# A change to a kernel

A Trainium2 kernel in raw Bass. Each change is traced through the code before it is run; then its result is given, and at the end why.

## The inputs

From the reference program:

~~~python
D_MODEL = 1024
BATCH = 1
SEQ = 256
DEPTH = 2
N_HEADS = 8
N_KV_HEADS = 2
HEAD_DIM = 64
ATTN_WIDTH = N_HEADS * HEAD_DIM
KV_WIDTH = N_KV_HEADS * HEAD_DIM
WINDOW = 128
ROT_DIM = HEAD_DIM // 4
ROPE_THETA = 500000.0
HGRN_HEADS = 4
HGRN_HEAD_DIM = 128
HGRN_WIDTH = HGRN_HEADS * HGRN_HEAD_DIM
CHUNK = 64
NORM_EPS = 1e-6
MASK_VALUE = -1e30
SPLITS = (ATTN_WIDTH, KV_WIDTH, KV_WIDTH, ATTN_WIDTH,
          HGRN_WIDTH, HGRN_WIDTH, HGRN_WIDTH, HGRN_WIDTH,
          D_MODEL, D_MODEL)
IN_WIDTH = 2 * ATTN_WIDTH + 2 * KV_WIDTH + 4 * HGRN_WIDTH + 2 * D_MODEL
DEPTH_2 = 1
N_ATT_HEADS = 8
ATT_WIDTH = N_ATT_HEADS * HEAD_DIM
Q_BLOCK = 128
CONV_WIDTH = 512
CONV_K = 3
N_GROUPS = 4
EXPERTS_PER_GROUP = 4
N_EXPERTS = N_GROUPS * EXPERTS_PER_GROUP
TOP_K_IN_GROUP = 2
D_EXPERT = 256
PLE_DIM = 256
EPS = 1e-6
NEG_INF = -1e30
PROJ_SIZES = (ATT_WIDTH, ATT_WIDTH, ATT_WIDTH, N_ATT_HEADS,
              CONV_WIDTH, CONV_WIDTH, CONV_WIDTH, D_MODEL, D_MODEL)
def setup_inputs(seed=0):
    out = dict(first_inputs(seed))
    for name, value in second_inputs(seed + 1).items():
        if name != "x":
            out[name + "_2"] = value
    return out
def setup_inputs(seed=0):
    import zlib
    import numpy as np
    out = dict(_drawn_inputs(seed))
    spreads = {}
    factors = {'attn_sinks': 8.0,
     'lb_logits': 6.515,
     'q_norm_g_2': 3.968,
     'k_norm_g_2': 4.785,
     'b_rg_2': 3.176,
     'b_re_2': 21.435,
     'ple_norm_g_2': 6.364}
    for name, (base, spread) in spreads.items():
        noise = np.random.default_rng([zlib.crc32(name.encode()), seed]).standard_normal(out[name].shape)
        drawn = base * np.exp(spread * noise) if base else spread * noise
        out[name] = __import__('jax').numpy.asarray(drawn.astype(out[name].dtype))
    for name, factor in factors.items():
        out[name] = (out[name] * factor).astype(out[name].dtype)
    return out
~~~

## The kernel

This version passes the check below. Parts that the changes do not touch are left out, as marked.

~~~python
from contextlib import ExitStack
import numpy as np
import concourse.bass as bass
from concourse import mybir
F32 = mybir.dt.float32
F32R = mybir.dt.float32r
I32 = mybir.dt.int32
U8 = mybir.dt.uint8
ALU = mybir.AluOpType
ACT = mybir.ActivationFunctionType
AX = mybir.AxisListType.X
P = 128
TT = 2
D = 1024
HEAD = 64
KT = D // P
W = 512
RING = 3
# ... lines 19 to 45 left out
STEPS = 16
def step_tiles():
    out = []
    for s in range(STEPS):
        out += [("up0", s), ("up1", s)]
        if s >= 2:
            out.append(("down", s - 2))
    return out + [("down", STEPS - 2), ("down", STEPS - 1)]
EXPERT_TILES = step_tiles()
# ... lines 55 to 60 stand in the diff
    return t - RING if t < TM + RING else None if t == TM + RING else t - RING - 1
def loads_of(t):
    return sum(slot(u) == slot(t) for u in range(t + 1))
# ... lines 64 to 105 left out
def build(nc, A, out):
    ctx = ExitStack()
    with ctx:
# ... lines 109 to 144 left out
        ident = sb("ident", [P, P])
# ... lines 146 to 156 left out
        ones = sb("ones", [P, P])
# ... lines 158 to 161 left out
        hst = sb("hst", [P, 32])
# ... lines 163 to 171 left out
        one = sb("one", [P, 4])
# ... lines 173 to 215 left out
        tri = sc128[:, 0:256]
# ... lines 217 to 224 left out
        pl, pg = pl_t, pg_t
# ... lines 226 to 245 left out
        ghot, unequal = part(790, TT, 4), part(800, 4)
        shifted, exps_ = part(450, 40), part(490, 40)
        sq_a, sq_b, is_at = part(534, 4, 4), part(550, 4, 4), part(566, 4, 4)
        by_size, minus_at, order, before = part(582, 4), part(586, 4), part(590, 4), part(594, 4)
        at_group, pairs = part(804, 4, 4), part(820, 4, 2)
        slot_of_g, slot_of, share = part(598, TT, 4), part(606, TT), part(608, TT, 4)
        full, full2, four, at_hot = part(616, TT, 4, 4), part(648, TT, 4, 4), part(680, TT, 4), part(688, TT, 4)
        weights, slots = part(696, TT, 17), part(730, 2, 17)
        slot_id, group_id = part(764, 2), part(766, 4)
        below = part(774, 4, 4)
        mm = [ctx.enter_context(nc.psum_tensor(f"mm{i}", [P, 1024], F32)) for i in range(2)]
        aux = [ctx.enter_context(nc.psum_tensor(f"aux{i}", [P, 1024], F32)) for i in range(2)]
        raw_loaded = [sem(f"raw_loaded{i}") for i in range(RING + 1)]
        hi_split, lo_split, tile_done = sem("hi_split"), sem("lo_split"), sem("tile_done")
        mm_free = [sem(f"mm_free{i}") for i in range(2)]
        aux_ready = [sem(f"aux_ready{i}") for i in range(2)]
        aux_free = [sem(f"aux_free{i}") for i in range(2)]
        in_norm_w, in_rows, in_pos, in_sinks, in_small, in_fw, in_p = (
            sem(n) for n in ("in_norm_w", "in_rows", "in_pos", "in_sinks", "in_small", "in_fw", "in_p"))
        in_x = [sem(f"in_x{h}") for h in range(2)]
        x_ready, std_ready = sem("x_ready"), sem("std_ready")
        hT_hi_ready, hT_lo_ready = sem("hT_hi_ready"), sem("hT_lo_ready")
        names = ("ident_ready", "iota_ready", "amask_ready", "cols_ready", "setup_pe", "lb_in", "lb_exp",
# ... lines 269 to 271 left out
                 "qk_ready", "v_ready", "qT_ready", "kT_ready", "S_ready", "p_ready", "sinkexp_in",
                 "sinkexp_ready", "pT_ready", "z_ready", "g_ready", "gate_in", "gate_ready", "osq_ready", "oss_ready",
                 "ostd_ready", "b_ready", "bT_hi_ready", "bT_lo_ready", "a_ready", "aT_hi_ready", "aT_lo_ready",
# ... lines 275 to 285 stand in the diff
        def tile_width(tile):
            return tile[2] * tile[4]
        rows = [("norm_w", A["norm_w"].rearrange("l (k c) -> (l k) c", c=P)),
# ... lines 289 to 296 left out
        def load_rows(engine, some, loaded):
            for name, src in some:
                a = COL_AT[name]
                dst = colrows[a:a + COL_COUNT[name], :]
                if src.shape[1] < P:
                    dst = dst.rearrange("r (two c) -> r two c", two=2)
                    src = src.unsqueeze(1).broadcast_to([1, 2, HEAD])
                engine.dma_start(dst, src).then_inc(loaded, 16)
        def load_x(engine, h):
            c = slice(h * W, (h + 1) * W)
# ... lines 307 to 310 left out
        def _(sp):
            def load(t, halves, sofar):
                sp.wait_ge(lo_split, sofar + 1)
                sp.sem_inc(S["load_begun"], 1)
                (dst, src), second = halves
                if t % NT1 == 0:
                    sp.dma_start(dst, src).then_inc(S["half_loaded"], 16)
                    sp.sem_inc(raw_loaded[slot(t)], 16)
                else:
                    sp.dma_start(dst, src).then_inc(raw_loaded[slot(t)], 16)
                sp.dma_start(*second).then_inc(raw_loaded[slot(t)], 16)
            def halves(t, tile, layer=None):
                matrix, k0, nk, col, width = tile
                w = A[matrix] if layer is None else A[matrix][layer]
                src = w[k0 * P:(k0 + nk) * P, col:col + width].rearrange("(k p) n -> p k n", p=P)
                dst = raws[slot(t)][:, 0:nk * width].rearrange("p (k n) -> p k n", n=width)
                return [(dst[:, 0:nk // 2], src[:, 0:nk // 2]), (dst[:, nk // 2:nk], src[:, nk // 2:nk])]
            def load_late(t, halves_):
                if slot_before(t) is not None:
                    sp.wait_ge(lo_split, RING + slot_before(t) + 1)
                else:
                    sp.wait_ge(S["router_ready"], 1)
                for dst, src in halves_:
                    sp.dma_start(dst, src).then_inc(raw_loaded[slot(t)], 16)
            def expert_halves(t, e, part):
                if part == "down":
                    src = A["w_down_2"][e].rearrange("(p k) n -> p (k n)", k=2)
# ... lines 338 to 349 left out
            for h in range(2):
                sp.dma_start(f_bias[64 * h:64 * h + 8, :], A["b_f_2"].unsqueeze(1)).then_inc(S["f_bias_in"], 16)
            for a, n, src in ((8, 4, A["b_rg_2"]), (12, 16, A["b_re_2"])):
                sp.dma_start(bias[:, a:a + n], src.partition_broadcast(P)).then_inc(in_small, 16)
            sp.dma_start(wf[:], A["w_in_2"][:, 1536:1544].rearrange("(k p) n -> p k n", p=P)).then_inc(in_small, 16)
            sp.dma_start(wr[:, :, 0:4], A["w_rg_2"].rearrange("(k p) n -> p k n", p=P)).then_inc(in_small, 16)
            sp.dma_start(wr[:, :, 4:20], A["w_re_2"].rearrange("(k p) n -> p k n", p=P)).then_inc(in_small, 16)
            for i in range(NT2):
                load(T2 + i, halves(T2 + i, B2_TILES[i]), T2 + i)
                if i == 0:
                    sp.wait_ge(hT_lo_ready, 4 * KT)
                    sp.dma_start(fw, A["final_norm_w"].partition_broadcast(P)).then_inc(in_fw, 16)
                if i == 1:
                    sp.wait_ge(S["b_ready"], 2)
                    sp.dma_start(p_tok, A["p_2"].rearrange("(t p) n -> p t n", p=P)).then_inc(in_p, 16)
            src = A["w_ple_2"].rearrange("(k p) n -> p k n", p=P)
            dst = raws[slot(TM)].rearrange("p (k n) -> p k n", n=D)
            load_late(TM, [(dst[:, k], src[:, k]) for k in range(2)])
            sp.wait_ge(S["order_ready"], 1)
            first = []
            for key in EXPERT_TILES:
                kind, s = key
                t = AT_TILE[key]
                if kind == "up0" and s < 4:
                    first.append(sp.value_load(order_i[:, s:s + 1], min_val=0, max_val=3))
                part = {"up0": 0, "up1": 1, "down": "down"}[kind]
# ... lines 376 to 396 stand in the diff
            def step(ins):
                angle_count[0] += 1
                ins.then_inc(S["angle_chain"], 1)
                pool.wait_ge(S["angle_chain"], angle_count[0])
            def rope_angles():
# ... lines 402 to 408 left out
                step(pool.tensor_scalar(rope_t[:, 1], rope_t[:, 1], 12582912.0, None, ALU.add))
# ... lines 410 to 416 left out
                step(pool.tensor_scalar(rope_t[:, 4], rope_t[:, 0], np.pi / 2, None, ALU.add))
# ... lines 418 to 422 left out
            pool.memset(ident[:], 0.0).then_inc(S["pool_chain"], 1)
# ... lines 424 to 444 left out
            pool.dma_start(ffn_gain[:], A["ffn_norm_g_2"].rearrange("(p k) -> p k", k=KT)).then_inc(S["ffn_gain_in"], 16)
# ... lines 446 to 450 left out
            pool.memset(tri, 1.0).then_inc(S["pool_chain"], 1)
# ... lines 452 to 456 left out
            pool.affine_select(out=sel3, in_=sel3, compare_op=ALU.not_equal, fill=-1.0, base=-64,
                               pattern=[[-1, 8], [0, P]], channel_multiplier=1).then_inc(S["selneg_ready"], 1)
            pool.affine_select(out=tri[:, 0:P], in_=tri[:, 0:P], compare_op=ALU.is_ge, fill=0.0, base=0,
                               pattern=[[1, P]], channel_multiplier=-1).then_inc(S["tri_ready"], 1)
# ... lines 461 to 467 left out
            pool.tensor_tensor(pairs, at_group[:, :, 0:2], at_group[:, :, 2:4], ALU.add).then_inc(S["order_chain"], 1)
            pool.wait_ge(S["order_chain"], 2)
            pool.tensor_tensor(order, pairs[:, :, 0], pairs[:, :, 1], ALU.add).then_inc(S["order_chain"], 1)
            pool.wait_ge(S["order_chain"], 3)
            pool.tensor_copy(order_i, order[0:1, :]).then_inc(S["order_ready"], 1)
        @block.tensor
        def _(pe):
# ... lines 475 to 478 left out
            def products(dst, lhs, k, tt, rhs, start, stop):
                a_hi = lhs[0][:, k, tt * P:(tt + 1) * P]
                a_lo = lhs[1][:, k, tt * P:(tt + 1) * P]
                pe.matmul(dst, a_hi, rhs[0], start=start, stop=False, skip_group_check=True)
                pe.matmul(dst, a_hi, rhs[1], start=False, stop=False, skip_group_check=True)
                return pe.matmul(dst, a_lo, rhs[0], start=False, stop=stop, skip_group_check=True)
            def tile_parts(t, n, width=2048):
                return [w[slot(t)][:, 0:width].rearrange("p (k n) -> p k n", n=n) for w in (his, los)]
            def use_tile(t, sofar, body, n, width=2048, first_half=None):
                if first_half is None:
                    pe.wait_ge(lo_split, sofar + (RING + 1))
                body(tile_parts(t, n, width)).then_inc(tile_done, 1)
            def products_T(dst, w, k, c, acts, start, stop):
                cs = slice(c * P, (c + 1) * P)
# ... lines 493 to 495 left out
            def first_products(dst, w, acts, acts_wait, first_half):
                pe.wait_ge(S["half_hi"], first_half)
                for k in range(2):
                    acts_wait(k)
                    for c in range(4):
                        cs = slice(c * P, (c + 1) * P)
# ... lines 502 to 509 left out
            def group_T(tiles, first, sofar, acts, turn, acts_wait=None, between=None, mid=None, first_half=None):
                pair, value = turn
                pe.wait_ge(mm_free[pair], value)
                for j in range(len(tiles)):
                    def body(parts):
# ... lines 515 to 533 left out
            def group(tiles, first, sofar, lhs, turn, lhs_wait=None, between=None, mid=None, in_aux=False, first_half=None):
# ... lines 535 to 537 left out
                for j, tile in enumerate(tiles):
# ... lines 539 to 541 left out
                    def body(parts):
# ... lines 543 to 565 left out
            def transposes(turn, blocks):
                ps = begin(turn)
# ... lines 568 to 574 left out
            def spread_r(turn, n):
                pe.wait_ge(S["diag_ready"], n)
                ps = begin(turn)
# ... lines 578 to 580 left out
            hT, aT, bT = (hT_hi, hT_lo), (aT_hi, aT_lo), (bT_hi, bT_lo)
# ... lines 582 to 585 left out
            def score_unit(turn, u, qpart, kpart, bias2):
                ps = begin(turn)
# ... lines 588 to 600 left out
            def pv(turn, u, n, vpart):
                pe.wait_ge(S["pT_ready"], n * 3 + (u + 1))
                ps = begin(turn)
# ... lines 604 to 624 left out
            with pe.Fori(0, 2) as L:
                def job(name):
                    return AUX1.turn(name, L)
                def level(j):
                    name = f"L{j}"
                    pe.wait_ge(S["W_ready"], level_count(j, L))
                    ps = begin(job(name))
# ... lines 632 to 642 left out
                def hgrn_out():
# ... lines 644 to 646 left out
                    ps = begin(job("OH"))
# ... lines 648 to 721 left out
            def forget_logits():
                pe.wait_ge(S["wf_lo_ready"], 1)
                ps = begin(job("FL"))[:, 0:256]
# ... lines 725 to 735 left out
            def scores2(u):
                if u == 0:
# ... lines 738 to 740 left out
                    pe.wait_ge(S["selneg_ready"], 1)
# ... lines 742 to 780 left out
            for i, name in enumerate(("o0", "o1")):
                group(B2_TILES[t:t + 2], T2 + t, T2 + t, hT, MM2.turn(name), hT_part(5) if i == 0 else None,
# ... lines 783 to 785 left out
            def router(half):
                pe.wait_ge(S["xT_ready"], 4 * half + 4)
                if half == 0:
                    pe.wait_ge(in_small, 16 * 5)
                for tt in range(TT):
                    for k in range(4 * half, 4 * half + 4):
                        last = pe.matmul(logits_at[:, tt * W:tt * W + 20], xT[:, k, tt * P:(tt + 1) * P], wr[:, k, :],
                                         start=k == 0, stop=k == KT - 1, skip_group_check=True)
                if half == 1:
                    last.then_inc(S["router_ready"], 1)
# ... lines 796 to 806 stand in the diff
                for tt in range(TT):
                    last = products(mm[c][:, tt * W:(tt + 1) * W], aT, 2 + k, tt,
                                    [q[:, k, c * W:(c + 1) * W] for q in tile_parts(TM, D)], k == 0, k == 1)
# ... lines 810 to 819 left out
            ple(1, 1).then_inc(tile_done, 1)
            pe.wait_ge(S["pick_ready"], 2)
            pe.wait_ge(S["x_hi_ready"], 2)
            pe.wait_ge(S["x_lo_ready"], 2)
            for h in range(2):
                pe.wait_ge(S["ple_taken"], h + 1)
                for i, (x_part, tt) in enumerate(((x_hi, 0), (x_hi, 1), (x_lo, 0), (x_lo, 1))):
# ... lines 827 to 832 left out
            def slot_products():
                pe.wait_ge(S["slot_diag_ready"], 1)
# ... lines 835 to 846 left out
            def up(s, part):
# ... lines 848 to 856 left out
                for k in range(4):
                    if s == 0:
                        pe.wait_ge(hT_lo_ready, 6 * KT + 4 * part + k + 1)
                        if k < 3:
                            pe.wait_ge(S["quarter_lo"], 3 * part + k + 1)
# ... lines 862 to 865 left out
                    for w in WINDOWS[s % 4]:
# ... lines 867 to 870 left out
                        last = pe.matmul(dst, a_lo, q[0][:, k], start=False, stop=part == 1 and k == 3,
                                         skip_group_check=True)
                last.then_inc(tile_done, 1)
# ... lines 874 to 882 left out
            def down(s):
# ... lines 884 to 886 left out
                parts = tile_parts(t, D)
# ... lines 888 to 894 left out
                last.then_inc(tile_done, 1)
            for s in range(STEPS):
# ... lines 897 to 900 left out
                if s >= 2:
                    down(s - 2)
            hidden_T(STEPS - 1)
            down(STEPS - 2)
            down(STEPS - 1)
            for w in range(2):
                for c in range(2):
                    bank = aux[0] if c == 0 else mm[0]
# ... lines 909 to 912 left out
                    for tt in range(TT):
                        for i, y in enumerate((y_hi[w], y_lo[w])):
                            last = pe.matmul(bank[:, tt * W:(tt + 1) * W], pick_T[:, w, tt * P:(tt + 1) * P],
                                             y[:, c * W:(c + 1) * W], start=w == 0 and i == 0, stop=w == 1 and i == 1,
                                             skip_group_check=True)
# ... lines 918 to 927 stand in the diff
                for j in range(2):
                    t = TG + 2 * c + j
                    def body(parts):
                        for k in range(4):
                            if c == 0:
                                pe.wait_ge(hT_lo_ready, 7 * KT + 4 * j + k + 1)
                            for tt in range(TT):
                                last = products(bank[:, tt * W:(tt + 1) * W], hT, 4 * j + k, tt, [q[:, k, :] for q in parts],
# ... lines 936 to 946 stand in the diff
        @block.scalar
        def _(act):
            act.sem_inc(hi_split, RING)
            load_rows(act, rows[:1], in_norm_w)
            act.wait_ge(S["consts_ready"], 1)
            act.activation(hst[:, 31:32], one[:, 1:2], ACT.Copy)
            chain = [0]
            def link(ins):
                chain[0] += 1
                ins.then_inc(S["act_chain"], 1)
                act.wait_ge(S["act_chain"], chain[0])
            def release(ins, free, value, event):
                ins.then_inc(free, 1)
                act.wait_ge(free, value + 1)
                act.sem_inc(event, 1)
            def hi(t, width, sofar, loads):
                act.wait_ge(raw_loaded[slot(t)], loads)
                act.wait_ge(tile_done, sofar + 1)
                act.activation(w_hi[:, slot(t), 0:width], raw[:, slot(t), 0:width], ACT.Copy).then_inc(hi_split, 1)
            def hi_in_halves(t, sofar, loads, n):
                act.wait_ge(S["half_loaded"], n * 16 + 16)
                act.wait_ge(tile_done, sofar + 1)
                act.activation(w_hi[:, slot(t), 0:1024], raw[:, slot(t), 0:1024], ACT.Copy).then_inc(S["half_hi"], 1)
                act.wait_ge(raw_loaded[slot(t)], loads)
                act.activation(w_hi[:, slot(t), 1024:2048], raw[:, slot(t), 1024:2048], ACT.Copy).then_inc(hi_split, 1)
            def squares(h, halves):
                if halves is not None:
                    act.wait_ge(x_ready, halves)
                for tt in range(TT):
                    ins = act.activation(E[0][:, tt * W:(tt + 1) * W], x[:, tt, h * W:(h + 1) * W], ACT.Square,
                                         accum_out=st[:, 2 * h + tt:2 * h + tt + 1])
                link(ins)
                if h == 0:
                    link(act.activation(st[:, 4:6], st[:, 0:2], ACT.Identity, bias=one[:, 0:1], scale=1.0 / D))
            def root():
                for tt in range(TT):
                    ins = act.activation(st[:, 6 + tt:7 + tt], st[:, 2 + tt:3 + tt], ACT.Sqrt, bias=st[:, 4 + tt:5 + tt],
                                         scale=1.0 / D)
                ins.then_inc(std_ready, 1)
            def split_T(turn, h, gains, use):
                pair, value = turn
                act.wait_ge(aux_ready[pair], value)
                for k in range(4):
                    act.activation(hT_hi[:, 4 * h + k, :], aux[pair][:, k * 256:(k + 1) * 256], ACT.Copy,
                                   scale=gains[:, 4 * h + k:4 * h + k + 1]).then_inc(hT_hi_ready, 1)
            def exps(u, n, n_heads):
                act.wait_ge(S["S_ready"], n * 3 + (u + 1))
                w = 1024 // n_heads
                for i in range(n_heads):
                    src = s_ring[:, u % 2, i * w:(i + 1) * w]
# ... lines 997 to 1012 left out
            with act.Fori(0, 2) as L:
# ... lines 1014 to 1059 left out
                def kv_out():
                    pair, value = MM1.turn("kv", L)
                    act.wait_ge(S["k_taken"], L + 1)
                    for tt in range(TT):
                        ins = act.activation(v_sb[:, tt, :], mm[pair][:, tt * W + P:tt * W + 2 * P], ACT.Copy,
                                             scale=r[:, tt:tt + 1])
# ... lines 1066 to 1087 left out
                def b_split():
                    pair, value = AUX1.turn("BT", L)
                    act.wait_ge(aux_ready[pair], value)
                    act.activation(bT_hi[:, :, :].rearrange("p a b -> p (a b)"), aux[pair][:, :], ACT.Copy,
                                   scale=lcols[:, 8:9]).then_inc(S["bT_hi_ready"], 1)
# ... lines 1093 to 1163 left out
            def head_norm(i, name):
# ... lines 1165 to 1167 left out
                for tt in range(TT):
                    ins = act.activation(E[0][:, tt * W:(tt + 1) * W], mm[pair][:, tt * W:(tt + 1) * W], ACT.Square,
                                         scale=r[:, tt:tt + 1])
# ... lines 1171 to 1202 left out
            def hi_late(t):
                act.wait_ge(raw_loaded[slot(t)], 32 * loads_of(t))
                if slot_before(t) is not None:
                    act.wait_ge(tile_done, RING + slot_before(t) + 1)
# ... lines 1207 to 1209 left out
            def router_in(h):
                pair, value = AUX2.turn("R%d" % h)
                act.wait_ge(aux_ready[pair], value)
                for k in (0, 1):
                    act.activation(xT[:, 4 * h + k, :], aux[pair][:, k * 256:(k + 1) * 256], ACT.Copy,
                                   scale=gains_of("ffn_norm")[:, 4 * h + k:4 * h + k + 1]).then_inc(S["xT_ready"], 1)
            def root_table():
                act.activation(hst[:, 31:32], one[:, 1:2], ACT.Sqrt)
            def x_high(h):
                act.wait_ge(x_ready, 7 + h)
# ... lines 1220 to 1234 left out
            for c in range(2):
                if c == 0:
                    act.wait_ge(S["ple_done"], 1)
                else:
                    act.wait_ge(tile_done, TM + RING + 1)
                act.activation(pl[:, :, c * W:(c + 1) * W], mm[c][:, :].rearrange("p (t n) -> p t n", t=TT), ACT.Copy
                               ).then_inc(S["ple_taken"], 1)
            act.wait_ge(S["pick_ready"], 2)
            for tt in range(TT):
                ins = act.activation(diag[:, tt, :], ident[:], ACT.Copy, scale=slot_of[:, tt:tt + 1])
            ins.then_inc(S["slot_diag_ready"], 1)
            act.wait_ge(S["ffn_gain_in"], 16)
            def high_quarter(t, k):
                ins = act.activation(quarter(his[slot(t)], k), quarter(raws[slot(t)], k), ACT.Copy)
                ins.then_inc(S["quarter_hi"] if k < 3 else hi_split, 1)
            for h in range(2):
# ... lines 1251 to 1257 stand in the diff
                    act.activation(hT_hi[:, 4 * h + k, :], mm[h][:, k * 256:(k + 1) * 256], ACT.Copy,
                                   scale=ffn_gain[:, 4 * h + k:4 * h + k + 1]).then_inc(hT_hi_ready, 1)
            act.wait_ge(raw_loaded[slot(TM + 2)], 32 * loads_of(TM + 2))
# ... lines 1261 to 1266 stand in the diff
            def silu(s):
                act.wait_ge(tile_done, RING + AT_TILE["up1", s] + 1)
                for w in WINDOWS[s % 4]:
                    src = aux[0][:, w * W:w * W + 256] if s % 4 == 0 else aux[s % 2][:, 0:256]
                    ins = act.activation(sil[:, s % 2, w, :], src, ACT.Silu, scale=slots[:, w, 16:17])
                ins.then_inc(S["sil_ready"], 1)
            def eT_part(t, s):
                if s % 4 == 0:
                    return t[:, 0:2, :].rearrange("p a b -> p (a b)"), aux[1][:, W:2 * W]
                c = slice(0, P) if s % 4 == 1 else slice(P, 2 * P)
                return t[:, 0:2, c], aux[1][:, W:2 * W].rearrange("p (a b) -> p a b", a=2)[:, :, c]
            def eT_high(s):
                act.wait_ge(S["eT_ready"], s + 1)
                dst, src = eT_part(bT_hi if s % 2 else aT_hi, s)
                act.activation(dst, src, ACT.Copy).then_inc(S["eT_hi_ready"], 1)
            for s in range(STEPS):
                hi_late(AT_TILE["up0", s] + RING + 1)
                if s >= 1:
# ... lines 1285 to 1293 stand in the diff
            hi_late(TG + 2)
            act.wait_ge(tile_done, RING + AT_TILE["down", 15] + 1)
            for c in range(2):
# ... lines 1297 to 1319 stand in the diff
            def link(ins):
                chain[0] += 1
                ins.then_inc(S["dve_chain"], 1)
                dve.wait_ge(S["dve_chain"], chain[0])
            def release(ins, free, value, event=None):
                ins.then_inc(free, 1)
                dve.wait_ge(free, value + 1)
                if event is not None:
                    dve.sem_inc(event, 1)
            def tt_(out_, a, b, op):
                return dve.tensor_tensor(out_, a, b, op)
# ... lines 1331 to 1337 left out
            def hold(ins):
                setup_count[0] += 1
                ins.then_inc(S["setup_chain"], 1)
                dve.wait_ge(S["setup_chain"], setup_count[0])
# ... lines 1342 to 1355 left out
            dve.sem_inc(lo_split, RING)
# ... lines 1357 to 1360 left out
            def low_in_halves(t, sofar, n):
                dve.wait_ge(S["half_hi"], n + 1)
                tt_(w_lo[:, slot(t), 0:1024], raw[:, slot(t), 0:1024], w_hi[:, slot(t), 0:1024].bitcast(F32), ALU.subtract
                    ).then_inc(S["half_lo"], 1)
# ... lines 1365 to 1369 left out
            dve.sem_inc(S["consts_ready"], 1)
# ... lines 1371 to 1378 left out
            dve.sem_inc(S["gain_now"], 1)
# ... lines 1380 to 1417 left out
            def softmax_in(u, n, turn, sinks):
# ... lines 1419 to 1425 left out
                src = aux[pair][:, :].rearrange("p (h k) -> p h k", h=nh)
# ... lines 1427 to 1470 left out
            def add_x(turn, done, c, banks=mm, free=mm_free):
                pair, value = turn
                dve.wait_ge(tile_done, done)
                cs = slice(c * W, (c + 1) * W)
# ... lines 1475 to 1515 left out
            with dve.Fori(0, 2) as L:
# ... lines 1517 to 1586 left out
                def level_factors(j):
# ... lines 1588 to 1590 left out
                    def half(t, i):
# ... lines 1592 to 1597 left out
                    dve.sem_inc(S["level_seen"], 1)
# ... lines 1599 to 1797 left out
            steps = {
# ... lines 1799 to 1814 left out
                28: [lambda: add_x(MM2.turn("o1"), LAST2["o1"] + RING + 1, 1), lambda: dve.sem_inc(x_ready, 1)],
# ... lines 1816 to 1830 left out
            def constants():
                dve.wait_ge(S["iota_done"], 2)
# ... lines 1833 to 1846 left out
            def split_low(t):
                dve.wait_ge(hi_split, t + RING + 1)
                tt_(los[slot(t)], raws[slot(t)], his[slot(t)].bitcast(F32), ALU.subtract).then_inc(lo_split, 1)
# ... lines 1850 to 1859 left out
            for tt in range(TT):
                ins = dve.scalar_tensor_tensor(out=logits[:, tt, :], in0=aux[AUX2.turn("R0")[0]][:, tt * W:tt * W + 20],
                                               scalar=r[:, tt:tt + 1], in1=bias[:, 8:28], op0=ALU.mult, op1=ALU.add)
            link(ins)
            fives = logits.rearrange("p t (s f) -> p (t s) f", f=4)
            def places(rows, picked, over_, level_, counted_, hot_):
# ... lines 1866 to 1871 left out
                link(tt_(over_, over_, level_, ALU.add))
                link(dve.tensor_reduce(counted_, over_, AX, ALU.add))
                link(ts_(hot_, counted_, picked, ALU.is_lt))
            places(logits[:, :, 0:4], 1.0, full, full2, at_hot, ghot)
            dve.sem_inc(S["ghot_ready"], 1)
# ... lines 1877 to 1883 stand in the diff
            of_h = unequal.unsqueeze(1).broadcast_to([P, 4, 4])
            link(tt_(sq_a, of_h, of_g, ALU.is_gt))
            link(dve.tensor_reduce(by_size, sq_a, AX, ALU.add))
            tt_(is_at, by_size.unsqueeze(1).broadcast_to([P, 4, 4]), group_id.unsqueeze(2).broadcast_to([P, 4, 4]), ALU.is_equal
                ).then_inc(S["at_ready"], 1)
            link(dve.scalar_tensor_tensor(out=minus_at, in0=by_size, scalar=0.0, in1=by_size, op0=ALU.is_equal, op1=ALU.add))
            link(dve.scalar_tensor_tensor(out=minus_at, in0=by_size, scalar=1.0, in1=minus_at, op0=ALU.is_equal,
                                          op1=ALU.subtract))
            at_h = minus_at.unsqueeze(1).broadcast_to([P, 4, 4])
# ... lines 1893 to 1899 stand in the diff
            for tt in range(TT):
                ts_(pick[:, tt, :], iota1[:], slot_of[:, tt:tt + 1], ALU.is_equal).then_inc(S["pick_ready"], 1)
# ... lines 1902 to 1909 left out
            def expert_weights():
                by_expert = taken.rearrange("p (t s) f -> p t s f", t=TT)[:, :, 1:5, :]
                sums = top.rearrange("p (t s) -> p t s", t=TT)
                link(dve.tensor_reduce(top, taken, AX, ALU.add))
                link(dve.tensor_reduce(sums[:, :, 0], ex.rearrange("p (t s) f -> p t s f", t=TT)[:, :, 0, :], AX, ALU.add))
                link(dve.reciprocal(top, top))
                link(tt_(share, ghot, sums[:, :, 0:1].broadcast_to([P, TT, 4]), ALU.mult))
# ... lines 1917 to 1919 left out
                dve.wait_ge(S["at_ready"], 1)
# ... lines 1921 to 1939 left out
            def low_quarter(t, k):
                if k < 3:
                    dve.wait_ge(S["quarter_hi"], 3 * (t - TM - 1) + k + 1)
                else:
                    dve.wait_ge(hi_split, t + RING + 1)
                tt_(quarter(los[slot(t)], k), quarter(raws[slot(t)], k), quarter(his[slot(t)], k).bitcast(F32), ALU.subtract
                    ).then_inc(S["quarter_lo"] if k < 3 else lo_split, 1)
# ... lines 1947 to 1960 left out
            dve.sem_inc(S["slots_taken"], 1)
            split_low(TM + 4)
            def hidden(s):
                dve.wait_ge(S["sil_ready"], s + 1)
                for w in WINDOWS[s % 4]:
                    src = aux[0][:, w * W + 256:(w + 1) * W] if s % 4 == 0 else aux[s % 2][:, 256:W]
# ... lines 1967 to 1972 left out
            def eT_part(t, s):
                if s % 4 == 0:
                    return t[:, 0:2, :].rearrange("p a b -> p (a b)"), aux[1][:, W:2 * W]
                c = slice(0, P) if s % 4 == 1 else slice(P, 2 * P)
                return t[:, 0:2, c], aux[1][:, W:2 * W].rearrange("p (a b) -> p a b", a=2)[:, :, c]
            def eT_rest(s):
                dve.wait_ge(S["eT_hi_ready"], s + 1)
                lo_, hi_ = (bT_lo, bT_hi) if s % 2 else (aT_lo, aT_hi)
                dst, src = eT_part(lo_, s)
                tt_(dst, src, eT_part(hi_, s)[0].bitcast(F32), ALU.subtract).then_inc(S["eT_lo_ready"], 1)
            def y_low(w, c):
                cs = slice(c * W, (c + 1) * W)
                dve.wait_ge(S["y_hi_ready"], 2 * w + c + 1)
                tt_(y_lo[w][:, cs], mm[w][:, cs], y_hi[w][:, cs].bitcast(F32), ALU.subtract).then_inc(S["y_lo_ready"], 1)
            for s in range(STEPS):
                split_low(AT_TILE["up0", s] + RING + 1)
                if s >= 1:
# ... lines 1990 to 2009 stand in the diff
                for k in range(4):
                    kk = 4 * h + k
                    if k % 2 == 0:
                        dve.wait_ge(hT_hi_ready, 7 * KT + kk + 2)
# ... lines 2014 to 2024 stand in the diff
    return (0, 8, 12)[u]
def kernel(**inputs):
# ... lines 2027 to 2041 left out
~~~

## The check

Each version is built for the chip and then run in the instruction-level simulator with its race detector on. The run must end, and the outputs must be finite and agree with the reference within bounds. A version can fail by a data race, a semaphore race, a deadlock, NaN or inf, wrong values, a read of memory that it has not written, or a refusal by the build. The simulator fills memory that was never written with NaN and refuses most reads of bytes that still belong to an earlier tile.

## Change 1, to the kernel above

~~~diff
--- before.py
+++ after.py
@@ -55,6 +55,8 @@
 AT_TILE = {key: TM + 1 + i for i, key in enumerate(EXPERT_TILES)}
 TG = TM + 1 + len(EXPERT_TILES)
 WINDOWS = [(0, 1), (0,), (1,), (1,)]
+LAST_PIECES = [(0, 0, W), (1, 0, W // 2), (1, W // 2, W)]
+OUT_PIECES = [(tt, 0, W) for tt in range(TT)] + [(tt, W + a, W + b) for tt, a, b in LAST_PIECES]
 def slot(t):
     return t % RING if t < TM + RING else RING if t == TM + RING else slot(t - RING - 1)
 def slot_before(t):
@@ -275,11 +277,11 @@
                  "wf_zero", "wf_hi_ready", "wf_lo_ready", "f_bias_in", "f_abs", "f_exp", "cT_ready", "qsq_ready", "qss_ready",
                  "qstd_ready", "q2_ready", "y_ready", "x1_ready",
                  "pT_lo_ready", "xT_ready", "x_hi_ready", "x_lo_ready", "router_ready", "shift_ready", "exp_ready",
-                 "ffn_gain_in", "iota_done", "consts_ready", "ghot_ready", "rank_ready", "order_ready", "at_ready", "order_chain", "pick_ready", "slot_diag_ready",
+                 "ffn_gain_in", "iota_done", "consts_ready", "ghot_ready", "rank_ready", "total_ready", "order_ready", "at_ready", "order_chain", "pick_ready", "slot_diag_ready",
                  "weights_ready", "slots_ready", "slots_taken", "gather_ready", "ple_done", "ple_taken",
                  "sil_ready", "hid_ready", "eT_ready", "eT_hi_ready", "eT_lo_ready", "y_hi_ready", "y_lo_ready",
                  "scatter_ready", "tail_T_ready", "pg_half",
-                 "pg_ready", "final_ready", "out_done", "selneg_ready", "tri_ready", "setup_chain", "angle_chain", "level_seen", "load_begun", "first_loaded0", "first_loaded1", "first_loaded2", "first_loaded3", "quarter_hi", "quarter_lo", "half_loaded", "half_hi", "half_lo",
+                 "pg_ready", "final_ready", "out_done", "selneg_ready", "tri_ready", "setup_chain", "angle_chain", "level_seen", "load_begun", "first_loaded0", "first_loaded1", "quarter_hi", "quarter_lo", "half_loaded", "half_hi", "half_lo",
                  "dve_chain", "act_chain", "pool_chain")
         S = {n: sem(n) for n in names}
         block = ctx.enter_context(nc.Block())
@@ -376,21 +378,19 @@
                 pieces = expert_halves(t, first[s % 4] * 4 + s // 4, part)
                 if t == TM + 1:
                     sp.wait_ge(lo_split, RING + slot_before(t) + 1)
-                    for k in range(4):
+                    for half in range(2):
                         for dst, src in pieces:
-                            c = slice(k * 256, (k + 1) * 256)
-                            sp.dma_start(dst[:, c], src[:, c]).then_inc(S["first_loaded%d" % k], 16)
+                            c = slice(half * W, (half + 1) * W)
+                            sp.dma_start(dst[:, c], src[:, c]).then_inc(S["first_loaded%d" % half], 16)
                     sp.sem_inc(raw_loaded[slot(t)], 32)
                 else:
                     load_late(t, pieces)
             for i, tile in enumerate(group_tiles("w_pg_2", 0, W, KT) + group_tiles("w_pg_2", W, W, KT)):
                 load_late(TG + i, halves(TG + i, tile))
-            for c in range(2):
-                for tt in range(TT):
-                    sp.wait_ge(S["final_ready"], 2 * c + tt + 1)
-                    sp.dma_start(out[tt * P:(tt + 1) * P, c * W:(c + 1) * W], x[:, tt, c * W:(c + 1) * W]
-                                 ).then_inc(S["out_done"], 16)
-            sp.wait_ge(S["out_done"], 64)
+            for i, (tt, a, b) in enumerate(OUT_PIECES):
+                sp.wait_ge(S["final_ready"], i + 1)
+                sp.dma_start(out[tt * P:(tt + 1) * P, a:b], x[:, tt, a:b]).then_inc(S["out_done"], 16)
+            sp.wait_ge(S["out_done"], 16 * len(OUT_PIECES))
         @block.gpsimd
         def _(pool):
             angle_count = [0]
@@ -796,11 +796,13 @@
             def ranks():
                 pe.wait_ge(S["ghot_ready"], 1)
                 ps = aux[1]
-                pe.matmul(ps[:, 0:4], tri[:, 0:P], ghot[:, 0, :], start=True, stop=True)
-                pe.matmul(ps[:, 8:12], ones[:], ghot[:, 0, :], start=True, stop=False)
-                pe.matmul(ps[:, 8:12], tri[:, 0:P], ghot[:, 1, :], start=False, stop=True)
                 pe.matmul(ps[:, 16:20], ones[:], ghot[:, 0, :], start=True, stop=False)
-                pe.matmul(ps[:, 16:20], ones[:], ghot[:, 1, :], start=False, stop=True).then_inc(S["rank_ready"], 1)
+                pe.matmul(ps[:, 16:20], ones[:], ghot[:, 1, :], start=False, stop=True).then_inc(S["total_ready"], 1)
+                ps = aux[0]
+                pe.matmul(ps[:, 0:8], tri[:, 0:P], ghot.rearrange("p t g -> p (t g)"), start=True, stop=False,
+                          skip_group_check=True)
+                pe.matmul(ps[:, 4:8], ones[:], ghot[:, 0, :], start=False, stop=True, skip_group_check=True
+                          ).then_inc(S["rank_ready"], 1)
             def ple(c, k):
                 if k == 0:
                     pe.wait_ge(mm_free[c], MM2.turn(("o0", "o1")[c])[1] + 1)
@@ -918,10 +920,12 @@
                     if w == 1:
                         last.then_inc(S["scatter_ready"], 1)
             for h in range(2):
-                pe.wait_ge(x_ready, 9 + h)
                 dst = aux[1] if h == 0 else mm[1]
-                for i, (k, tt) in enumerate((k, tt) for k in range(4 * h, 4 * h + 4) for tt in range(TT)):
-                    last = pe.transpose(dst[:, i * P:(i + 1) * P], x[:, tt, k * P:(k + 1) * P], ident[:])
+                for tt in range(TT):
+                    pe.wait_ge(x_ready, 9 + 2 * h + tt)
+                    for k in range(4):
+                        last = pe.transpose(dst[:, k * 256 + tt * P:k * 256 + (tt + 1) * P],
+                                            x[:, tt, (4 * h + k) * P:(4 * h + k + 1) * P], ident[:])
                 last.then_inc(S["tail_T_ready"], 1)
             for c in range(2):
                 bank = aux[0] if c == 0 else mm[0]
@@ -936,11 +940,11 @@
                                                 j == 0 and k == 0, j == 1 and k == 3)
                         return last
                     def last_body(parts):
-                        for tt in range(TT):
+                        for tt, a, b in LAST_PIECES:
                             for k in range(4):
-                                last = products(bank[:, tt * W:(tt + 1) * W], hT, 4 + k, tt, [q[:, k, :] for q in parts],
+                                last = products(bank[:, tt * W + a:tt * W + b], hT, 4 + k, tt, [q[:, k, a:b] for q in parts],
                                                 False, k == 3)
-                            if tt == 0:
+                            if b < W or tt == 0:
                                 last.then_inc(S["pg_half"], 1)
                         return last
                     use_tile(t, t, body if t < TG + 3 else last_body, W)
@@ -1251,7 +1255,7 @@
                 if h == 1:
                     act.wait_ge(tile_done, RING + slot_before(TM + 1) + 1)
                     for k in range(4):
-                        act.wait_ge(S["first_loaded%d" % k], 32)
+                        act.wait_ge(S["first_loaded%d" % (k // 2)], 32)
                         high_quarter(TM + 1, k)
                 act.wait_ge(S["gather_ready"], h + 1)
                 for k in range(4):
@@ -1261,6 +1265,7 @@
             act.wait_ge(tile_done, RING + slot_before(TM + 2) + 1)
             for k in range(4):
                 high_quarter(TM + 2, k)
+            act.activation(hst[:, 31:32], one[:, 1:2], ACT.Silu)
             hi_late(TM + 3)
             hi_late(TM + 4)
             act.wait_ge(S["slots_taken"], 1)
@@ -1285,9 +1290,10 @@
                     eT_high(s - 1)
                 silu(s)
                 hi_late(AT_TILE["up1", s] + RING + 1)
+                if s == STEPS - 1:
+                    eT_high(s)
                 if s >= 2 and AT_TILE["down", s - 2] + RING + 1 < TG + 4:
                     hi_late(AT_TILE["down", s - 2] + RING + 1)
-            eT_high(STEPS - 1)
             act.wait_ge(tile_done, RING + AT_TILE["down", 13] + 1)
             for c in range(2):
                 act.activation(y_hi[0][:, c * W:(c + 1) * W], mm[0][:, c * W:(c + 1) * W], ACT.Copy).then_inc(S["y_hi_ready"], 1)
@@ -1297,23 +1303,27 @@
                 act.activation(y_hi[1][:, c * W:(c + 1) * W], mm[1][:, c * W:(c + 1) * W], ACT.Copy).then_inc(S["y_hi_ready"], 1)
             hi_late(TG + 3)
             for h in range(2):
-                squares(h, 9 + h)
                 act.wait_ge(S["tail_T_ready"], h + 1)
                 src = aux[1] if h == 0 else mm[1]
                 for k in range(4):
                     kk = 4 * h + k
                     act.activation(hT_hi[:, kk, :], src[:, k * 256:(k + 1) * 256], ACT.Copy,
                                    scale=gains_of("ple_norm")[:, kk:kk + 1]).then_inc(hT_hi_ready, 1)
+            for h in range(2):
+                squares(h, 10 + 2 * h)
             root()
             act.wait_ge(S["r_ready"], 6)
-            for c in range(2):
-                for tt in range(TT):
-                    if c == 1 and tt == 0:
-                        act.wait_ge(S["pg_half"], 1)
-                    else:
-                        act.wait_ge(tile_done, TG + 2 * c + (RING + 2))
-                    act.activation(pg[:, tt, c * W:(c + 1) * W], (aux[0] if c == 0 else mm[0])[:, tt * W:(tt + 1) * W],
-                                   ACT.Sigmoid, scale=r[:, tt:tt + 1]).then_inc(S["pg_ready"], 1)
+            act.wait_ge(tile_done, TG + (RING + 2))
+            for tt in range(TT):
+                act.activation(pg[:, tt, 0:W], aux[0][:, tt * W:(tt + 1) * W], ACT.Sigmoid, scale=r[:, tt:tt + 1]
+                               ).then_inc(S["pg_ready"], 1)
+            for i, (tt, a, b) in enumerate(LAST_PIECES):
+                if i < 2:
+                    act.wait_ge(S["pg_half"], i + 1)
+                else:
+                    act.wait_ge(tile_done, TG + 2 + (RING + 2))
+                act.activation(pg[:, tt, W + a:W + b], mm[0][:, tt * W + a:tt * W + b], ACT.Sigmoid, scale=r[:, tt:tt + 1]
+                               ).then_inc(S["pg_ready"], 1)
         @block.vector
         def _(dve):
             chain = [0]
@@ -1877,7 +1887,7 @@
             link(dve.tensor_reduce(top, fives, AX, ALU.max))
             tt_(shifted.rearrange("p (s f) -> p s f", f=4), fives, top.unsqueeze(2).broadcast_to([P, 10, 4]), ALU.subtract
                 ).then_inc(S["shift_ready"], 1)
-            dve.wait_ge(S["rank_ready"], 1)
+            dve.wait_ge(S["total_ready"], 1)
             link(dve.scalar_tensor_tensor(out=unequal, in0=aux[1][:, 16:20], scalar=4.0, in1=group_id, op0=ALU.mult,
                                           op1=ALU.subtract))
             of_g = unequal.unsqueeze(2).broadcast_to([P, 4, 4])
@@ -1893,7 +1903,8 @@
             link(tt_(sq_b, at_h, minus_at.unsqueeze(2).broadcast_to([P, 4, 4]), ALU.is_gt))
             link(tt_(sq_b, sq_b, aux[1][:, 16:20].unsqueeze(1).broadcast_to([P, 4, 4]), ALU.mult))
             link(dve.tensor_reduce(before, sq_b, AX, ALU.add))
-            link(tt_(slot_of_g, aux[1][:, 0:16].rearrange("p (t n) -> p t n", t=TT)[:, :, 0:4],
+            dve.wait_ge(S["rank_ready"], 1)
+            link(tt_(slot_of_g, aux[0][:, 0:8].rearrange("p (t n) -> p t n", t=TT),
                      before.unsqueeze(1).broadcast_to([P, TT, 4]), ALU.add))
             link(tt_(slot_of_g, slot_of_g, ghot, ALU.mult))
             link(dve.tensor_reduce(slot_of, slot_of_g, AX, ALU.add))
@@ -1990,20 +2001,20 @@
                     eT_rest(s - 1)
                 hidden(s)
                 split_low(AT_TILE["up1", s] + RING + 1)
-                if s >= 2 and AT_TILE["down", s - 2] + RING + 1 < TG + 4:
+                if 2 <= s < STEPS - 1:
                     split_low(AT_TILE["down", s - 2] + RING + 1)
             eT_rest(STEPS - 1)
-            for c in range(2):
-                y_low(0, c)
-            split_low(TG + 2)
-            for c in range(2):
-                y_low(1, c)
+            for w in range(2):
+                for c in range(2):
+                    y_low(w, c)
+                if w == 0:
+                    split_low(TG + 1)
             for c in range(2):
                 dve.wait_ge(S["scatter_ready"], c + 1)
                 cs = slice(c * W, (c + 1) * W)
-                link(tt_(x[:, :, cs], x[:, :, cs], (aux[0] if c == 0 else mm[0])[:, :].rearrange("p (t n) -> p t n", t=TT), ALU.add))
-                dve.sem_inc(x_ready, 1)
-            split_low(TG + 3)
+                for tt in range(TT):
+                    tt_(x[:, tt, cs], x[:, tt, cs], (aux[0] if c == 0 else mm[0])[:, tt * W:(tt + 1) * W], ALU.add
+                        ).then_inc(x_ready, 1)
             for h in range(2):
                 dve.wait_ge(S["tail_T_ready"], h + 1)
                 src = aux[1] if h == 0 else mm[1]
@@ -2014,11 +2025,12 @@
                     dve.scalar_tensor_tensor(out=hT_lo[:, kk, :], in0=src[:, k * 256:(k + 1) * 256],
                                              scalar=gains_of("ple_norm")[:, kk:kk + 1], in1=hT_hi[:, kk, :].bitcast(F32),
                                              op0=ALU.mult, op1=ALU.subtract).then_inc(hT_lo_ready, 1)
+            split_low(TG + 2)
+            split_low(TG + 3)
             compute_r(5)
-            for c in range(2):
-                for tt in range(TT):
-                    dve.wait_ge(S["pg_ready"], 2 * c + tt + 1)
-                    cs = slice(c * W, (c + 1) * W)
+            for i, (tt, a, b) in enumerate(OUT_PIECES):
+                    dve.wait_ge(S["pg_ready"], i + 1)
+                    cs = slice(a, b)
                     link(tt_(pg[:, tt, cs], pg[:, tt, cs], pl[:, tt, cs], ALU.mult))
                     tt_(x[:, tt, cs], x[:, tt, cs], pg[:, tt, cs], ALU.add).then_inc(S["final_ready"], 1)
 def a_at(u):
~~~

### Trace

1. The hunks in order.
 - Constants: `LAST_PIECES` = (0,0,512), (1,0,256), (1,256,512). `OUT_PIECES` has five pieces of `x`.
 - Names: adds `total_ready`, drops `first_loaded2` and `first_loaded3`.
 - SP: the first expert tile loads in two column halves; five output DMAs.
 - `ranks`: totals stay in `aux[1][:, 16:20]`, ranks move to `aux[0][:, 0:8]`.
 - PE tail transposes: per-`tt` waits on `x_ready`.
 - `last_body`: three pieces in `mm[0]`, `pg_half` raised twice.
 - ACT: `first_loaded` index, a Silu warm-up, `eT_high(15)` moved, `squares` after `hT_hi`, five sigmoids.
 - DVE: wait names, rank source, order of `split_low`, per-`tt` adds into `x`, five final pieces.

2. First loads. There are two entries in `pieces`, so each half raises its own semaphore by 2*16 = 32. Quarters 0 and 1 wait on `first_loaded0`, quarters 2 and 3 on `first_loaded1`, each for 32. Columns 0:512 hold the old slices k = 0, 1 and 512:1024 hold k = 2, 3. All 32 are needed, so neither transfer can be only partly landed. This closes.

3. `ranks`. The first matmul gives tri*g0 in 0:4 and tri*g1 in 4:8; the second adds ones*g0 to 4:8 with `start=False`. Its bits were set by the first, so it accumulates. That equals the old pair 0:4 and 8:12. `ghot` is `part(790, TT, 4)`, eight adjacent columns, so the merge is legal, and `(p (t n))` on 0:8 with t=2 gives n=4. Is `aux[0]`, or the logits, still being read? The DVE logits read is followed by `link(ins)` before `places` and before `ghot_ready`, which PE awaits. The router transposes were consumed before the router matmuls through `xT_ready`. DVE reads totals in `aux[1]` while PE may write `aux[0]`: different banks. The ranks read follows `dve.wait_ge(S["rank_ready"], 1)`. The printed later PE work passes `pick_ready` 2 before the gather. Lines 810 to 819 are left out; the printed `ple` drain uses `mm[c]`.

4. Split order near the end. `EXPERT_TILES` has 48 entries; up0 15 is index 43, up1 15 is 44, and down 13, 14, 15 are 45, 46, 47. With TG = TM+49, the +4 tiles are TG-1, TG, TG+1, TG+2, TG+3. DVE at s=15 now splits TG-1 and TG, then runs `eT_rest(15)`, `y_low(0, *)`, TG+1, `y_low(1, *)`, and after `hT_lo` TG+2 and TG+3. Each tile is split once and in order, so the `lo_split` counts hold.

5. Can that order deadlock? ACT at s=15 does `silu(15)`, `hi_late(TG)` (needs up1 15 done), then `eT_high(15)`. The latter needs PE's `hidden_T(15)`, which needs DVE's `hidden(15)`, fed by `sil_ready` 16. PE has issued down(13) before that. `hi_late(TG+1)` then needs down 13 done, which holds. ACT writes `y_hi[0]`, so `y_low(0, *)` goes on. `hi_late(TG+2)` needs down 14, whose weights TG-2 were split earlier; SP can load TG+2 after that split. No cycle results.

6. `x_ready`. It stands at 8 before the tail. The four adds give 9 and 10 for c=0, 11 and 12 for c=1. PE waits 9+2h+tt = 9, 10, 11, 12. The transpose layout k*256+tt*128 equals the old i*128 with i=2k+tt. Does c=0 of the gate product overwrite `aux[0]` under the DVE add? PE passed `x_ready` 12 first, so both `aux[0]` and `mm[0]` have been read. `squares(h, 10+2h)` waits 10 and 12. The removed `link` left the final DVE read of `x` ordered through `x_ready`, PE, then `tail_T_ready`.

7. The Silu warm-up rewrites `hst[:, 31:32]`, as the Copy and Sqrt warm-ups on the same ACT queue do. The Trainium skill's ScalarE page says that a switch of table set costs a load, so this is scheduling only, and `one` is already in use. No consumer of this column is printed.

8. Tail splits and gate tiles. PE runs TG and TG+1 into `aux[0]`, gated by `hT_lo_ready` per k. It then needs `lo_split` for TG+2 and TG+3, which DVE does after all eight `hT_lo` pieces. Those need the transposes already issued and ACT's `hT_hi` pieces, neither of which needs those two splits. ACT reads `aux[0]` at `tile_done` TG+5, the value for tile TG+1 (t+4).

9. `last_body`, tile TG+3, bank = `mm[0]`, [P, 1024] F32, so two 2 KiB banks: columns 0:512 and 512:1024.
 - Piece (0,0,512): writes 0:512, `tt == 0`, `pg_half` becomes 1.
 - Piece (1,0,256): writes 512:768, `b < W`, `pg_half` becomes 2.
 - Piece (1,256,512): writes 768:1024, no `pg_half`; its last matmul raises `tile_done`.

 The counts agree with ACT's waits 1, 2 and TG+7.

10. Are the ACT reads kept off the bank PE is writing? For i=0 ACT reads 0:512 while PE writes 512:1024: separate banks, and this was the old scheme. For i=1 ACT waits only `act.wait_ge(S["pg_half"], i + 1)` = 2, then reads `mm[0][:, tt * W + a:tt * W + b]` = 512:768. PE is free to issue `products(bank[:, tt * W + a:tt * W + b], ...)` for 768:1024, 4*3 = 12 matmuls, in that same bank on all four quadrants. Nothing makes those matmuls wait for the ACT read, and ACT does not wait for `tile_done`.

11. Does another wait close it? ACT's `r_ready` 6 comes from `compute_r(5)`, which DVE runs after `split_low(TG + 3)`, while PE still has tile TG+3 to multiply. It does not depend on PE finishing that tile. The addresses are disjoint, but the Trainium skill's PSUM page says that a TensorE write with a ScalarE read on one bank and quadrant raises `PSUM_COLLISION` even at disjoint columns, and tells the author to guard by bank. Elsewhere the kernel keeps this rule: the `hT_lo` pieces wait for pairs, so ACT has moved to the next bank. The suspicion stands.

12. Output. DVE handles piece i after `pg_ready` i+1 and raises `final_ready` to i+1. SP sends five DMAs and waits for 80 = 16*5. The DVE multiply on W:W+256 and the ACT write on W+256:2W of `pg` are disjoint. This closes.

13. Weighing. The loads, ranks, split order, `x_ready` counts and output counts all close. One fault is left: the second gate piece is read by ACT in the upper bank of `mm[0]` while PE fills the rest of that bank, with no ordering between them. It comes at the end of the run, and nothing earlier was found to fail. The forecast is a PSUM bank conflict, reported as a race. The remaining doubt is whether the detector treats disjoint columns of one bank as a conflict.

Verdict before the run: it fails with a data race (chance of passing: 20 in 100).

### Result

The version failed with a data race.

~~~text
PsumBankConflict: PSUM bank conflict (core 0): Activation READ(mm0) and the earlier PE WRITE(mm0) both use PSUM bank 1, partitions 0-31, and nothing orders them: the earlier instruction is PE instruction #4841 and engine Activation is only synchronized with PE instructions through #4829.
Prior Instruction I-5213 :  PE Matmult out=[dt.float32@mm0_set+768:[[1024, 128], [1, 256]]] in=[dt.float32r@sb_w_hi_set+3840:[[6144, 128], [1, 256]], dt.float32r@sb_hT_lo_set+1920:[[2048, 128], [1, 128]]] start_tensor_calc=False stop_tensor_calc=True tile_size=(128, 128) tile_position=(0, 0)  update:S[tile_done]++1
Current Instruction I-6146 : ACT Activation wait:S[pg_half]>=2 out=[dt.float32@sb_pg_t_55_set+1536:[[2048, 128], [1, 256]]] in=[dt.float32@mm0_set+512:[[1024, 128], [1, 256]], 0, dt.float32@sb_r_set+1:[[2, 128], [1, 1]], 0] func=ActivationFunctionType.Sigmoid  update:S[pg_ready]++1
~~~

## Trying a fix

Steps 10 and 11 found this: PE #4841 is the last of the 12 matmuls into `mm[0]` 768:1024, while ACT, synchronized through #4829 by `pg_half` 2, reads 512:768 in bank 1. The third piece needs its own bank from tile TG+2 onwards; `aux[1]` keeps the early read.

~~~diff
--- before.py
+++ after.py
@@ -930,4 +930,7 @@
             for c in range(2):
                 bank = aux[0] if c == 0 else mm[0]
+                gate_pieces = LAST_PIECES if c == 1 else [(tt, 0, W) for tt in range(TT)]
+                def gate_at(tt, a, b):
+                    return aux[1][:, 0:b - a] if a > 0 else bank[:, tt * W + a:tt * W + b]
                 for j in range(2):
                     t = TG + 2 * c + j
@@ -936,6 +939,6 @@
                             if c == 0:
                                 pe.wait_ge(hT_lo_ready, 7 * KT + 4 * j + k + 1)
-                            for tt in range(TT):
-                                last = products(bank[:, tt * W:(tt + 1) * W], hT, 4 * j + k, tt, [q[:, k, :] for q in parts],
+                            for tt, a, b in gate_pieces:
+                                last = products(gate_at(tt, a, b), hT, 4 * j + k, tt, [q[:, k, a:b] for q in parts],
                                                 j == 0 and k == 0, j == 1 and k == 3)
                         return last
@@ -943,5 +946,5 @@
                         for tt, a, b in LAST_PIECES:
                             for k in range(4):
-                                last = products(bank[:, tt * W + a:tt * W + b], hT, 4 + k, tt, [q[:, k, a:b] for q in parts],
+                                last = products(gate_at(tt, a, b), hT, 4 + k, tt, [q[:, k, a:b] for q in parts],
                                                 False, k == 3)
                             if b < W or tt == 0:
@@ -1323,5 +1326,6 @@
                 else:
                     act.wait_ge(tile_done, TG + 2 + (RING + 2))
-                act.activation(pg[:, tt, W + a:W + b], mm[0][:, tt * W + a:tt * W + b], ACT.Sigmoid, scale=r[:, tt:tt + 1]
+                src = aux[1][:, 0:b - a] if a > 0 else mm[0][:, tt * W + a:tt * W + b]
+                act.activation(pg[:, tt, W + a:W + b], src, ACT.Sigmoid, scale=r[:, tt:tt + 1]
                                ).then_inc(S["pg_ready"], 1)
         @block.vector
~~~

After `pg_half` 2 PE writes only `aux[1]`, so ACT's read of `mm[0]` has bank 1 to itself. The readers of the transposes in `aux[1]` finish before PE passes `hT_lo_ready` 7*KT+8, ahead of tile TG+2. Both tiles accumulate each piece in one place, with `start` once per bank, and no count changes. The remaining risk is a left-out late use of `aux[1]`, or a second fault that the first hid; both look small. Chance of passing: 88 in 100.

The patched version passed the check.

The pass confirms that the third piece in `aux[1]` leaves ACT's early read of `mm[0]` alone in its bank; the patched version was not run on a chip. The patch cures the fault and adds no wait, so the early read stays. It gives up the full-width product of the second row tile in TG+2, which becomes two half-width ones: 12 more matmuls. The printed lines show no other place to mend.

## Why change 1 failed

The deciding rule, from the Trainium skill's PSUM page and applied by the checker, is that order between two engines is owed per bank × quadrant, not per address. Before the change `pg_half` rose once, between the two banks of `mm[0]`, and the upper bank's sigmoid waited for `tile_done`. A chip is exposed too: the page reports `PSUM_COLLISION`, with mostly wrong data for the colliding reader, even at disjoint columns.

The trace in hindsight. Step 10 decided it, with step 9 giving the column ranges and step 11 ruling out `r_ready` as a rescue. The result settles step 13's doubt: the checker does treat disjoint columns of one bank as a conflict. Step 3 leans in part on left-out lines for other users of `aux[0]`, and step 6's starting value of 8 for `x_ready` is inferred from the waits. The patched version keeps both of those changes and passes.

To carry over. When a PSUM result is cut into smaller pieces so that a reader can start early, check which banks and quadrants the writer's matmuls after each early signal still touch. Where they touch the bank and quadrant that is being read, the reader must be ordered against them even if the columns are disjoint; where they go to another bank or another quadrant, the early read may stay.
